# A change to a kernel

A Trainium2 kernel in raw Bass. Each change is traced through the code before it is run; then its result is given, and at the end why.

## The inputs

From the reference program:

~~~python
D_MODEL = 2048
BATCH = 1
SEQ = 256
DEPTH = 1
MIX_WIDTH = D_MODEL
ATTN_HEAD_DIM = 64
ATTN_WIDTH = MIX_WIDTH // 2
ATTN_HEADS = ATTN_WIDTH // ATTN_HEAD_DIM
DILATION_PATTERNS = ((128, 1), (512, 4), (2048, 16))
QBLK = 128
GLA_WIDTH = MIX_WIDTH - ATTN_WIDTH
GLA_HEADS = 4
GLA_KEY_WIDTH = GLA_WIDTH // 2
GLA_HEAD_DK = GLA_KEY_WIDTH // GLA_HEADS
GLA_HEAD_DV = GLA_WIDTH // GLA_HEADS
GLA_GATE_RANK = 16
GLA_GATE_TAU = 16.0
GLA_CHUNK = 64
FFN_HIDDEN = -(-(8 * D_MODEL) // (3 * 256)) * 256
REL_BUCKETS = 32
REL_MAX_DISTANCE = 1024
NORM_EPS = 1e-6
IN_SIZES = (ATTN_WIDTH, ATTN_WIDTH, ATTN_WIDTH,
            GLA_KEY_WIDTH, GLA_KEY_WIDTH, GLA_WIDTH, GLA_WIDTH, 2 * GLA_GATE_RANK)
IN_WIDTH = 3 * ATTN_WIDTH + 2 * GLA_KEY_WIDTH + 2 * GLA_WIDTH + 2 * GLA_GATE_RANK
RET_HEADS = 4
RET_QK_DIM = 64
RET_V_DIM = 128
RET_WIDTH = RET_HEADS * RET_V_DIM
RET_CHUNK = 128
RET_COLS = 2 * RET_HEADS * RET_QK_DIM + 2 * RET_WIDTH
RWKV_HEADS = 8
RWKV_A_RANK = 96
def setup_inputs(seed=0):
    out = dict(first_inputs(seed))
    for name, value in second_inputs(seed + 1).items():
        if name != "x":
            out[name + "_2"] = value
    return out
def setup_inputs(seed=0):
    import zlib
    import numpy as np
    out = dict(_drawn_inputs(seed))
    spreads = {}
    factors = {'attn_norm_w': 2.85,
     'gla_gate_b_fwd': 4.306,
     'gla_gate_b_bwd': 4.354,
     'gla_norm_w': 6.629,
     'ffn_norm_w': 3.98,
     'rwkv_w_up_2': 64.0,
     'rwkv_a0_2': 8.0,
     'rwkv_k_k_2': 200.0,
     'rwkv_k_a_2': 8.0,
     'rwkv_ln_w_2': 64.0,
     'rwkv_ln_b_2': 200.0,
     'ffn_conv_b_2': 31.779,
     'norm_mix_2': 4.142,
     'norm_ffn_2': 12.69}
    for name, (base, spread) in spreads.items():
        noise = np.random.default_rng([zlib.crc32(name.encode()), seed]).standard_normal(out[name].shape)
        drawn = base * np.exp(spread * noise) if base else spread * noise
        out[name] = __import__('jax').numpy.asarray(drawn.astype(out[name].dtype))
    for name, factor in factors.items():
        out[name] = (out[name] * factor).astype(out[name].dtype)
    return out
~~~

## The kernel

This version passes the check below. Parts that the changes do not touch are left out, as marked.

~~~python
from contextlib import ExitStack
import math
import numpy as np
import concourse.bass as bass
from concourse import mybir
ALU = mybir.AluOpType
ACT = mybir.ActivationFunctionType
AX = mybir.AxisListType.X
F32 = mybir.dt.float32
R32 = mybir.dt.float32r
ds = bass.ds
P = 128
S = 256
ST = S // P
D = 2048
# ... lines 16 to 23 left out
GRANK = 16
# ... lines 25 to 35 left out
CH = 64
NCH = S // CH
LOADS = 4
UK, UN = 4, 512
# ... lines 40 to 97 left out
class Kit:
    def __init__(self, nc, ctx, ins, at):
        self.nc, self.ins, self.at = nc, ins, at
# ... lines 101 to 120 left out
        self.stat = sb("stat", [P, 64])
        self.modT = sb("modT", [P, 2 * KT])
        self.modcols = sb("modcols", [P, 6 * D // P])
        self.ps = ctx.enter_context(nc.psum_tensor("ps", [P, 8, 512], F32))
        self.weights_in = [self.sem(f"weights_in{i}") for i in range(LOADS)]
        self.w_hi, self.w_lo, self.a_hi, self.a_lo = (
            self.sem(n) for n in ("weights_hi", "weights_lo", "act_hi", "act_lo"))
        self.ada_w = [self.sem("ada_w0"), self.sem("ada_w1")]
        self.ada_acc, self.ada_sum, self.ada_out = (self.sem("ada_" + n) for n in ("acc", "sum", "out"))
        self.weights_used = self.sem("weights_used")
        self.pair_free = [self.sem(f"pair_free{i}") for i in range(2)]
        self.dve_order = self.sem("dve_order")
        self.act_order = self.sem("act_order")
        self.loaded = self.sem("loaded")
        self.x_added, self.added = self.sem("x_added"), 0
        self.down_sums, self.down_out = self.sem("down_sums"), 0
# ... lines 137 to 175 left out
    def cols(self, name, k):
        return self.col[:, COLS[name] + k:COLS[name] + k + 1]
    def dve(self, ins):
        self.dve_steps += 1
        ins.then_inc(self.dve_order, 1)
        self.nc.vector.wait_ge(self.dve_order, self.dve_steps)
# ... lines 182 to 185 left out
def flat(ap):
    return ap.rearrange("p a b -> p (a b)")
def load(kit, sp, l, i, src, split=None):
    if l >= LOADS:
        sp.wait_ge(kit.w_lo, (2 * (l - LOADS) + 2 if split is None else split) + 16 * i)
# ... lines 191 to 201 left out
def split_hi(kit, act, n, i, m=None):
    m = n if m is None else m
    act.wait_ge(kit.weights_in[(m // 2) % LOADS], 16 * (m // (2 * LOADS) + 1) + 32 * i)
    if n >= SPLITS:
        act.wait_ge(kit.weights_used, n - SPLITS + 1 + 16 * i)
    raw = raw_half(kit, m)
    kit.nc.scalar.activation(kit.slots(n, i)[0], raw, ACT.Copy).then_inc(kit.w_hi, 1)
def split_lo(kit, dve, n, i, m=None):
    dve.wait_ge(kit.w_hi, n + 1 + 16 * i)
    raw = raw_half(kit, n if m is None else m)
    hi, lo = kit.slots(n, i)
    kit.nc.vector.tensor_tensor(lo, raw, hi.bitcast(F32), ALU.subtract).then_inc(kit.w_lo, 1)
def multiply_block(kit, pe, x, form, j, n0, i, use, mid=None):
# ... lines 215 to 218 left out
    for u in range(8):
        n = n0 + u
        w_hi, w_lo = kit.slots(n, i)
        pe.wait_ge(kit.w_lo, n + 1 + 16 * i)
        for kk in range(2):
            k = 2 * u + kk
            a = kk * UN
            for m in range(3):
                for q in ((0, 1) if form == "rows" else (0, 2, 1, 3)):
# ... lines 228 to 240 left out
                    ins = nc.tensor.matmul(out, lhsT=lhsT, rhs=rhs, start=start and m == 0,
                                           stop=(k == KT - 1 and m == 2), skip_group_check=True)
        ins.then_inc(kit.weights_used, 1)
        if mid and u == 0:
            mid()
def run_turns(eng, start, turns, body):
# ... lines 247 to 249 left out
    elif turns - start == 1:
        body(start)
def bring_root(kit, col=33):
    kit.nc.scalar.activation(kit.stat[:, col:col + 1], kit.c("ones")[:, 0:1], ACT.Sqrt)
def rms_root(kit, act, r):
    act.wait_ge(kit.n_mean, r + 1)
    kit.nc.scalar.activation(kit.stat[:, 19:20], kit.stat[:, 19:20], ACT.Sqrt).then_inc(kit.n_rms, 1)
class Final:
    def __init__(self, kit, weight, down, wide, out):
# ... lines 259 to 264 stand in the diff
                                       ).then_inc(self.s_final, 1)
    def weighted(self, dve, t, n):
# ... lines 267 to 272 stand in the diff
        kit.nc.vector.reciprocal(stat[:, 20 + t:21 + t], stat[:, 18 + t:19 + t]).then_inc(kit.s_recip, 1)
        dve.wait_ge(kit.s_recip, 3 + t)
    def added(self, dve, n):
        kit, nc, stat = self.kit, self.kit.nc, self.kit.stat
        if n == 0:
            dve.wait_ge(kit.loaded, self.down.loaded)
            self.weighted(dve, 0, n)
        elif n == 2:
            dve.wait_ge(self.down.s_square, 3)
            kit.dve(nc.vector.tensor_reduce(stat[:, 16:17], stat[:, 0:3], AX, ALU.add))
            nc.vector.tensor_scalar(stat[:, 18:19], stat[:, 16:17], 1.0 / D, NORM_EPS, ALU.mult, ALU.add
# ... lines 284 to 303 stand in the diff
        kit.nc.scalar.activation(at, at, ACT.Sqrt).then_inc(kit.n_rms, 1)
    def scale(self, act, t):
        wide = self.wide[t][:, :]
        act.wait_ge(self.kit.s_recip, 3 + t)
        act.wait_ge(self.s_wide, 1 + t)
        self.kit.nc.scalar.activation(wide, wide, ACT.Copy, scale=self.kit.stat[:, 20 + t:21 + t]).then_inc(self.s_finals, 1)
# ... lines 310 to 315 stand in the diff
        x = self.kit.x
        sp.wait_ge(self.s_finals, 1)
# ... lines 318 to 330 stand in the diff
def spread(kit, out, col):
    return kit.nc.tensor.transpose(out, col.broadcast_to([P, P]), kit.c("ident"))
def turn_sums(kit, acc, bank):
    for q in range(8):
        step = kit.nc.tensor.transpose(kit.ps[:, bank + q // 4, (q % 4) * P:(q % 4 + 1) * P], acc[:, q * P:(q + 1) * P],
                                       kit.c("ident"))
    return step
def reduce_sums(kit, a, bank):
    return kit.nc.vector.tensor_reduce(kit.modcols[:, ds(a, 8)], kit.ps[:, bank:bank + 2, :].rearrange(
        "p b (q n) -> p (b q) n", n=P), AX, ALU.add)
def add_bias(kit, a, count):
    b = COLS["b_ada_2"] + a
    cols = kit.modcols[:, a:a + count]
    kit.dve(kit.nc.vector.tensor_tensor(cols, cols, kit.col[:, b:b + count], ALU.add))
class Ada:
    def __init__(self, kit, w, acc, free=None):
        self.kit, self.w, self.acc, self.free = kit, w, acc, free
    def load(self, sp, lead, j, m):
        kit = self.kit
# ... lines 350 to 359 left out
        nc, kit = self.kit.nc, self.kit
# ... lines 361 to 373 left out
    def sums(self, pe, lead, j, bank=6):
        nc, kit = self.kit.nc, self.kit
# ... lines 376 to 382 left out
    def turned(self, pe, lead, j, bank=6):
        kit = self.kit
# ... lines 385 to 388 left out
    def reduced(self, dve, lead, j, bank=6):
        kit = self.kit
        dve.wait_ge(kit.ada_sum, lead + j)
        reduce_sums(kit, 8 * (lead - 1) + 8 * j, bank).then_inc(kit.ada_out, 1)
    def copy(self, dve, lead, j, bank=6):
        kit = self.kit
# ... lines 395 to 407 left out
def multiply_part(kit, pe, part, n, u, x_hi, x_lo, begun=None):
    nc, j = kit.nc, part.j
    w_hi, w_lo = kit.slots(n)
    per = UNIT // part.width
    for step in range(3 * per):
# ... lines 413 to 424 left out
        for q in ((0, 1) if part.form == "rows" else (0, 2, 1, 3)):
# ... lines 426 to 437 left out
            ins = nc.tensor.matmul(out, lhsT=lhsT, rhs=rhs, start=start and m == 0, stop=ends and m == 2,
                                   skip_group_check=True)
    ins.then_inc(kit.weights_used, 1)
def small_vectors(kit):
    ins = kit.ins
# ... lines 443 to 473 left out
class FirstMixer:
# ... lines 475 to 483 left out
        self.kit, self.mem, ins = kit, mem, kit.ins
# ... lines 485 to 509 left out
        for half in range(2):
# ... lines 511 to 525 left out
        kit.units = n
        kit.pairs = counts
# ... lines 528 to 571 left out
        self.R = t("token_scale", 112, [P, S])
        self.sc = t("attn_sc", 105, [P, 3, 4, ST])
        self.last = t("gla_last", 105.25, [P, 2, GH * NCH])
# ... lines 575 to 604 left out
    def sync(self, sp):
        kit, ins, nc = self.kit, self.kit.ins, self.kit.nc
# ... lines 607 to 611 left out
        for c in range(4):
            if c < 2:
                raw = kit.raw[:, c, :].rearrange("p (k n) -> p k n", k=UK)
                for h in range(2):
                    cols = slice(c * UN + h * UN // 2, c * UN + (h + 1) * UN // 2)
# ... lines 617 to 620 left out
            else:
                cols = slice(c * UN, (c + 1) * UN)
# ... lines 623 to 635 left out
        for l in range(4, len(srcs)):
# ... lines 637 to 657 left out
            if l == 52:
                sp.wait_ge(self.s_O, GH)
                for c in range(4):
                    cols = slice(c * UN, (c + 1) * UN)
# ... lines 662 to 668 left out
        kit = self.kit
# ... lines 670 to 672 left out
        elif k in (2, 6, 8, 12):
# ... lines 674 to 683 left out
        kit, nc = self.kit, self.kit.nc
# ... lines 685 to 716 left out
    def turn_pack(self, pe, n):
        kit = self.kit
        if n:
            pe.wait_ge(self.s_col, n)
        _, w, _ = self.packs[n]
# ... lines 722 to 728 left out
        kit, nc, ps = self.kit, self.kit.nc, self.kit.ps
# ... lines 730 to 800 left out
    def logits(self, pe, h):
        kit, nc, ps = self.kit, self.kit.nc, self.kit.ps
# ... lines 803 to 808 left out
        q, k, _ = self.qkv[h // 8]
# ... lines 810 to 817 left out
        kit, nc, ps = self.kit, self.kit.nc, self.kit.ps
# ... lines 819 to 827 left out
        kit, nc, ps = self.kit, self.kit.nc, self.kit.ps
# ... lines 829 to 844 left out
        bank, half = {(0, 0): (5, 0), (1, 1): (5, 1), (1, 0): (6, 0), (0, 1): (6, 1), (0, 2): (4, 0), (1, 2): (7, 0)}[d, n]
# ... lines 846 to 849 left out
        return self.kit.nc.tensor.matmul(self.update(d, n), lhsT=self.krow[pb:pb + CH, d, t, h * GK:(h + 1) * GK],
                                         rhs=self.gv[pb:pb + CH, t, h * GV:(h + 1) * GV], start=True, stop=True)
    def gla_products(self, pe, h):
        kit, nc, ps = self.kit, self.kit.nc, self.kit.ps
# ... lines 854 to 884 left out
        kit, nc, ps = self.kit, self.kit.nc, self.kit.ps
# ... lines 886 to 891 left out
        for both in zip(lower, upper):
# ... lines 893 to 899 left out
        kit = self.kit
# ... lines 901 to 904 left out
        kit, nc = self.kit, self.kit.nc
# ... lines 906 to 920 left out
        kit, nc, ps = self.kit, self.kit.nc, self.kit.ps
        stat = kit.stat
# ... lines 923 to 1033 left out
        kit, nc = self.kit, self.kit.nc
        half = int(p.name[-1]) * UN
# ... lines 1036 to 1050 left out
        kit = self.kit
# ... lines 1052 to 1056 left out
        kit, nc = self.kit, self.kit.nc
# ... lines 1058 to 1072 left out
    def pack_out(self, dve, n):
        _, w, at = self.packs[n]
        dve.wait_ge(self.s_packT, n + 1)
        self.kit.nc.vector.tensor_copy(self.kit.col[:, at:at + w], self.kit.ps[:, 6, 0:w]).then_inc(self.s_col, 1)
    def scaled_out(self, dve, p):
        kit, nc = self.kit, self.kit.nc
# ... lines 1079 to 1085 left out
        R = self.R[:, :].unsqueeze(1).broadcast_to([P, 4, S])
# ... lines 1087 to 1096 left out
        kit, nc = self.kit, self.kit.nc
# ... lines 1098 to 1103 left out
    def vector_side(self, dve, n):
        kit, nc, ps, stat = self.kit, self.kit.nc, self.kit.ps, self.kit.stat
# ... lines 1106 to 1121 left out
        if n == self.STACK + 1:
            lo = slice(2 * 2 * GRANK, P)
# ... lines 1124 to 1176 left out
        for half in range(2):
# ... lines 1178 to 1197 left out
        kit, nc = self.kit, self.kit.nc
# ... lines 1199 to 1201 left out
        kit, nc, ps = self.kit, self.kit.nc, self.kit.ps
# ... lines 1203 to 1214 left out
    def gates(self, dve, n):
        kit, nc = self.kit, self.kit.nc
        A, B, G, last = self.A, self.B, self.G, self.last
# ... lines 1218 to 1257 left out
        kit, nc, ps = self.kit, self.kit.nc, self.kit.ps
# ... lines 1259 to 1274 left out
        kit, nc = self.kit, self.kit.nc
# ... lines 1276 to 1282 left out
        kit, nc = self.kit, self.kit.nc
# ... lines 1284 to 1301 left out
    def glu_hi(self, act, n):
        kit, nc, stat = self.kit, self.kit.nc, self.kit.stat
# ... lines 1304 to 1311 left out
        if off < 2 and 0 <= c < 4:
            for k in range(4 * c + 2 * off, 4 * c + 2 * off + 2):
                act.wait_ge(self.s_g2T, k + 1)
                nc.scalar.activation(self.x_hi2[:, k, :], kit.ps[:, 4 + k % 4, 0:S], ACT.Identity,
                                     scale=kit.cols("ffn_norm_w", k)).then_inc(self.s_g2hi, 1)
# ... lines 1317 to 1319 left out
        if n == self.R2 + 4:
            act.wait_ge(self.s_R, 2)
            nc.scalar.activation(self.R[:, :], kit.ps[:, 7, 0:S], ACT.Copy).then_inc(self.s_Rout, 1)
    def glu_lo(self, dve, n):
        kit, nc, stat = self.kit, self.kit.nc, self.kit.stat
# ... lines 1325 to 1342 left out
class Glu:
    def __init__(self, kit, mixer, ada, act_out, tmp, w_gate, w_up, head_next):
        self.kit, self.mixer, self.ada, self.tmp, self.head_next = kit, mixer, ada, tmp, head_next
        self.w_gate, self.w_up, self.outf = w_gate, w_up, flat(act_out)
        self.first, self.uses, self.lead = kit.units, list(kit.pairs), kit.ada_groups
# ... lines 1348 to 1351 left out
        kit.units = self.first + 16 * self.turns
        kit.pairs = [u + self.turns for u in self.uses]
        self.down = None
# ... lines 1355 to 1363 left out
        kit, first = self.kit, self.first
# ... lines 1365 to 1375 left out
    def tensor(self, pe):
        kit, mixer, first, uses = self.kit, self.mixer, self.first, self.uses
        x = mixer.x_hi2, mixer.x_lo2
        def body(i, j, _, summed):
            mid = (lambda: self.ada.turned(pe, self.lead, j)) if summed else None
            if isinstance(i, int) and i == 0:
                for pair in range(2):
                    part = Part("T", None, 0, pair, 8, ())
                    pe.wait_ge(kit.pair_free[pair], uses[pair] + 1)
                    for u in range(8):
# ... lines 1386 to 1388 left out
                        pe.wait_ge(kit.w_lo, n + 1)
# ... lines 1390 to 1399 left out
        kit, first = self.kit, self.first
# ... lines 1401 to 1411 left out
    def vector(self, dve):
        kit, nc, first, uses = self.kit, self.kit.nc, self.first, self.uses
        R = self.mixer.R[:, :].unsqueeze(1).broadcast_to([P, 4, S])
        by_token = lambda ap: ap.rearrange("p (m s) -> p m s", m=4)
        pair = lambda j: by_token(flat(kit.ps[:, 2 * j:2 * j + 2, :]))
        def body(i, j, half, summed):
            for s in range(16):
# ... lines 1419 to 1426 left out
                if s == 8:
                    if begun:
                        dve.wait_ge(self.mixer.s_Rout, 2)
                    dve.wait_ge(kit.weights_used, first + 8 + 16 * i)
                    nc.vector.tensor_tensor(by_token(self.tmp), pair(0), R, ALU.mult).then_inc(kit.pair_free[0], 1)
            if half is None:
                self.down.first_lo(dve)
            dve.wait_ge(kit.weights_used, first + 16 + 16 * i)
            nc.vector.tensor_tensor(pair(1), pair(1), R, ALU.mult).then_inc(self.s_up, 1)
            dve.wait_ge(self.s_up, 1 + i)
            dve.wait_ge(self.s_silu, 1 + i)
            nc.vector.tensor_tensor(self.outf[:, ds(4 * S * i, 4 * S)], self.tmp, flat(kit.ps[:, 2:4, :]), ALU.mult
                                    ).then_inc(kit.pair_free[1], 1)
        self.in_turns(dve, body)
class Down:
    def __init__(self, kit, w, w_tiles, actT, head_next, final_w, final_src, ring, gate=None, ada=None, accs=(),
                 weighted=None, ext=None):
        self.kit, self.w, self.w_tiles, self.actT, self.head_next = kit, w, w_tiles, actT, head_next
        self.final_w, self.final_src, self.gate, self.ada, self.accs = final_w, final_src, gate, ada, accs
        self.hi, self.lo = ring
# ... lines 1447 to 1455 stand in the diff
            self.s_y = kit.sem("x_weighted")
        self.s_square = kit.sem("square_sums" if weighted else "square_sums_2")
        self.final = self.next = None
        self.ext = ext
        self.lead = kit.ada_groups
        kit.ada_groups += len(accs)
        self.pairs = list(kit.pairs)
        kit.units = self.first + 2 * w_tiles
# ... lines 1464 to 1470 stand in the diff
                body(k, 0)
            return
        lead, turns = self.w_tiles % 8, self.w_tiles // 8
        for k in range(lead):
            body(k, 0)
# ... lines 1476 to 1478 left out
        for k in range(self.w_tiles - 8, self.w_tiles - 4):
            body(k, 0)
    def order(self, p):
        at = 2 * self.w_tiles - 8
        return divmod(p, 2) if p < at else (self.w_tiles - 4 + (p - at) % 4, (p - at) // 4)
    def source(self, p):
        if p >= 2 * self.w_tiles:
            return self.first + p
        k, half = self.order(p)
        return self.first + 2 * k + half
    def tail(self):
        return range(2 * self.w_tiles - 8, 2 * self.w_tiles)
    def sync(self, sp):
        kit, first, w_tiles = self.kit, self.first, self.w_tiles
        sp.wait_ge(kit.ada_sum, self.lead)
        sp.dma_start(self.final_w[:, :], self.final_src).then_inc(kit.loaded, 16)
# ... lines 1495 to 1516 left out
    def tensor(self, pe):
        kit, nc, first, w_tiles = self.kit, self.kit.nc, self.first, self.w_tiles
        R = len(self.hi)
        def unit(p, k, half, i):
            n = first + p
            w_hi, w_lo = kit.slots(n, i)
# ... lines 1523 to 1526 left out
            pe.wait_ge(kit.w_lo, n + 1 + 16 * i)
            for t in ((1, 0) if begun else range(ST)):
# ... lines 1529 to 1531 left out
                for m in range(3):
                    for q in range(2):
                        wh, wl = (x[:, q * UN:(q + 1) * UN] for x in (w_hi, w_lo))
                        lhsT, rhs = ((h, wh), (h, wl), (l, wh))[m]
                        ins = nc.tensor.matmul(kit.ps[:, 4 * t + 2 * half + q, :], lhsT=lhsT, rhs=rhs,
                                               start=(k == 0 and m == 0), stop=ends and m == 2, skip_group_check=True)
            ins.then_inc(kit.weights_used, 1)
# ... lines 1539 to 1542 left out
        tail = self.tail()
        def products(p, t, quarters):
            k, half = self.order(p)
            w_hi, w_lo = self.slot(p)
            h, l = (x[k % R][:, t * P:(t + 1) * P] for x in (self.hi, self.lo))
            for m, (lhsT, w) in enumerate(((h, w_hi), (h, w_lo), (l, w_hi))):
                for q in quarters:
# ... lines 1550 to 1555 stand in the diff
            ins = products(p, 0, range(2))
            if p in (tail[3], tail[7]):
                ins.then_inc(kit.down_sums, 1)
        for p in tail[:4]:
            products(p, 1, range(2)).then_inc(kit.weights_used, 1)
# ... lines 1561 to 1568 stand in the diff
            return tuple(w[:, x, :] for w in self.ext)
        return self.kit.slots(self.first + p)
    def tail_hi(self, act, p):
        kit, n, m = self.kit, self.first + p, self.source(p)
        x = p - (2 * self.w_tiles - 4)
# ... lines 1574 to 1576 left out
        if x == 0:
            act.wait_ge(kit.a_lo, self.k_lo + self.w_tiles)
        act.wait_ge(kit.weights_in[(m // 2) % LOADS], 16 * (m // (2 * LOADS) + 1))
        kit.nc.scalar.activation(self.ext[0][:, x, :], raw_half(kit, m), ACT.Copy).then_inc(kit.w_hi, 1)
    def next_hi(self, act, u):
        kit, n = self.kit, self.first + 2 * self.w_tiles + u
        act.wait_ge(kit.weights_in[(n // 2) % LOADS], 16 * (n // (2 * LOADS) + 1))
        act.wait_ge(kit.weights_used, self.first + 2 * self.w_tiles - 4)
        kit.nc.scalar.activation(kit.slots(n)[0], raw_half(kit, n), ACT.Copy).then_inc(kit.w_hi, 1)
    def tail_lo(self, dve, p):
        kit, n, m = self.kit, self.first + p, self.source(p)
# ... lines 1588 to 1591 left out
        hi, lo = (w[:, x, :] for w in self.ext)
        dve.wait_ge(kit.w_hi, n + 1)
        kit.nc.vector.tensor_tensor(lo, raw_half(kit, m), hi.bitcast(F32), ALU.subtract).then_inc(kit.w_lo, 1)
    def ada_sums(self, pe, a, q0=0, q1=8):
        kit = self.kit
# ... lines 1597 to 1604 left out
        kit, count, a = self.kit, len(self.accs), 8 * self.lead
# ... lines 1606 to 1611 left out
    def first_hi(self, act):
        for k in range(4):
            self.kit.nc.scalar.activation(self.hi[k], self.act_tile(k, 0), ACT.Copy).then_inc(self.kit.a_hi, 1)
# ... lines 1615 to 1617 left out
    def lo_tile(self, dve, k, i):
        kit, R = self.kit, len(self.hi)
# ... lines 1620 to 1624 left out
    def scalar(self, act):
        kit, nc, first, w_tiles = self.kit, self.kit.nc, self.first, self.w_tiles
        R = len(self.hi)
        def tile(k, i):
            if k >= 4:
                act.wait_ge(kit.weights_used, first + max(0, 2 * (k - R) + 2) + 16 * i)
            nc.scalar.activation(self.hi[k % R], self.act_tile(k, i), ACT.Copy).then_inc(kit.a_hi, 1)
# ... lines 1632 to 1650 left out
    def squares(self, act, n):
        kit, nc, at = self.kit, self.kit.nc, n
        a, b, t = self.ENDS[n]
        act.wait_ge(kit.x_added, self.added + n + 1)
        nc.scalar.activation(self.sums_of(n), kit.x[:, t, a:b], ACT.Square, accum_out=kit.stat[:, at:at + 1]
                             ).then_inc(self.s_square, 1)
        if self.weighted:
            y, junk = self.weighted
            act.wait_ge(self.s_y, n + 1)
            nc.scalar.activation(junk[:, t, a:b], y[:, t, a:b], ACT.Square, accum_out=kit.stat[:, 6 + at:7 + at]
                                 ).then_inc(self.s_square, 1)
    def vector(self, dve):
        kit, nc, first, w_tiles = self.kit, self.kit.nc, self.first, self.w_tiles
# ... lines 1664 to 1667 left out
        def unit(p, i, tail=False):
            if tail:
# ... lines 1670 to 1672 left out
            if steps:
                units = 2 * w_tiles - 15
# ... lines 1675 to 1677 left out
        def body(k, i):
            for p in (2 * k, 2 * k + 1):
                unit(p, i)
            self.lo_tile(dve, k + 4, i)
        self.in_turns(dve, body)
        for p in self.tail():
            if p + AHEAD < 2 * w_tiles:
                unit(p, 0, True)
        for n in range(len(self.ENDS)):
            self.add(dve, n)
            if n == 4 and not self.last:
                split_lo(kit, dve, first + 2 * w_tiles, 0)
            if self.final:
                self.final.added(dve, n)
            elif n == 2:
                self.next.recip_early(dve)
    def add(self, dve, n):
        kit, nc = self.kit, self.kit.nc
# ... lines 1696 to 1705 stand in the diff
        nc.vector.tensor_tensor(x, sums, x, ALU.add).then_inc(kit.x_added, 1)
        if self.weighted:
            dve.wait_ge(kit.loaded, self.loaded)
            dve.wait_ge(kit.x_added, self.added + n + 1)
            nc.vector.tensor_tensor(self.weighted[0][:, t, a:b], x, self.final_w[:, a:b], ALU.mult
                                    ).then_inc(self.s_y, 1)
class Turned:
    PIECES = (0, UN // 2), (UN // 2, UN), (UN, 2 * UN), (2 * UN, 3 * UN), (3 * UN, 4 * UN)
    def __init__(self, kit, rows, scaled, r, x_hi, x_lo, tmp, mod):
        self.kit, self.rows, self.scaled, self.r = kit, rows, scaled, r
        self.x_hi, self.x_lo, self.tmp, self.mod = x_hi, x_lo, tmp, mod
        self.before, self.pieces = KT * kit.turned, len(self.PIECES) * kit.turned
# ... lines 1718 to 1726 left out
        self.kit.nc.scalar.activation(out, src, ACT.Copy, scale=r).then_inc(self.kit.s_scaled[0], 1)
    def scale_early(self, act):
        kit = self.kit
# ... lines 1730 to 1737 left out
        kit = self.kit
        for n, (a, _) in enumerate(self.PIECES):
# ... lines 1740 to 1749 left out
        kit = self.kit
        pe.wait_ge(kit.s_scaled[0], self.pieces + 2)
        kit.nc.tensor.transpose(kit.ps[:, 4 + k, 0:P], self.scaled[0][:, 0, k * P:(k + 1) * P], kit.c("ident"))
    def hi(self, act, k):
        kit, nc, m = self.kit, self.kit.nc, self.mod
# ... lines 1755 to 1760 left out
    def lo(self, dve, k):
        kit, nc, m = self.kit, self.kit.nc, self.mod
# ... lines 1763 to 1771 left out
def wait_parts(kit, pe, turned, n, kk, m):
    if m == 0:
        pe.wait_ge(kit.s_xhi, turned.before + kk + 1)
        pe.wait_ge(kit.w_hi, n + 1)
    elif m == 1:
        pe.wait_ge(kit.s_xlo, turned.before + kk + 1)
    else:
        pe.wait_ge(kit.w_lo, n + 1)
def multiply_tiles(kit, pe, part, n, u, x_hi, x_lo, begun=None):
    nc, j = kit.nc, part.j
    w_hi, w_lo = kit.slots(n)
    spans = part.spans or [(q * P, (q + 1) * P) for q in range(4)]
    for step in range(6):
# ... lines 1785 to 1790 left out
        for q in ((0, 1) if part.form == "rows" else (0, 2, 1, 3)):
# ... lines 1792 to 1803 left out
            ins = nc.tensor.matmul(out, lhsT=lhsT, rhs=rhs, start=start and m == 0, stop=ends and m == 2,
                                   skip_group_check=True)
    ins.then_inc(kit.weights_used, 1)
class SecondMixer:
# ... lines 1808 to 1814 left out
    def __init__(self, kit, base, y, down):
        self.kit, ins = kit, kit.ins
        self.down, self.weighted, self.squares_in = down, down.s_y, down.s_square
# ... lines 1818 to 1832 left out
        for half in range(2):
# ... lines 1834 to 1836 left out
        for half, groups in enumerate(((2, 0), (3, 1))):
# ... lines 1838 to 1842 left out
        self.first = kit.units
# ... lines 1844 to 1852 left out
        kit.units = self.first + n
        kit.pairs = counts
# ... lines 1855 to 1860 left out
        (self.s_ups, self.s_mix, self.s_code, self.s_z, self.s_sw, self.s_sa, self.s_gate, self.s_gout,
         self.s_t1, self.s_G, self.s_Gm, self.s_eG, self.s_eGm) = (
            sem(n) for n in ("ups_in", "unmixed", "codes", "low_products", "decay_gate", "a_gate", "gate",
# ... lines 1864 to 1895 left out
        scaled = [t(f"m2_scaled{c}", 68 + 4 * c, [P, ST, UN]) for c in range(4)]
# ... lines 1897 to 1906 left out
        self.v, self.gate, self.bonus = t("rw_v", 80, T4), t("rw_gate", 84, T4), t("rw_bonus", 88, T4)
# ... lines 1908 to 1944 left out
        for half, at in enumerate(self.MOBA):
# ... lines 1946 to 1958 left out
    def sync(self, sp):
        kit, ins, nc = self.kit, self.kit.ins, self.kit.nc
# ... lines 1961 to 1968 left out
        for l in range(4, len(srcs)):
# ... lines 1970 to 1995 left out
            if l == 54:
                sp.wait_ge(self.s_rwout, 1)
                for c in range(4):
                    cols = slice(c * UN, (c + 1) * UN)
# ... lines 2000 to 2006 left out
    def tensor(self, pe):
        kit, nc = self.kit, self.kit.nc
# ... lines 2009 to 2017 left out
        for p in self.parts:
# ... lines 2019 to 2021 left out
            for u in range(p.units):
# ... lines 2023 to 2037 left out
                hi, lo = zip(*(self.unit_operand(p, u, kk) for kk in range(2)))
# ... lines 2039 to 2043 left out
        for u in range(p.units):
            hi, lo = zip(*(self.unit_operand(p, u, kk) for kk in range(2)))
            self.last_units(p, u, hi, lo, 1)
    def last_units(self, p, u, hi, lo, t):
        kit = self.kit
        w_hi, w_lo = kit.slots(self.first + p.start + u)
# ... lines 2050 to 2060 left out
    def unit_operand(self, p, u, kk):
        k = 2 * u + kk
        if p.name.startswith("out0"):
            hi, lo = self.mout[k] if k < 4 else (self.ohi[:, k - 4, :], self.olo[:, k - 4, :])
        elif p.name.startswith("out1"):
            hi, lo = self.mout[4 + k] if k < 4 else (self.yhi[:, k - 4, :], self.ylo[:, k - 4, :])
        else:
            hi, lo = self.x_hi[:, k, :], self.x_lo[:, k, :]
# ... lines 2069 to 2086 left out
        kit, stat = self.kit, self.headstat[:, 1, :]
# ... lines 2088 to 2096 left out
        kit, nc, ps = self.kit, self.kit.nc, self.kit.ps
# ... lines 2098 to 2202 left out
        kit, nc, ps = self.kit, self.kit.nc, self.kit.ps
# ... lines 2204 to 2217 left out
    def products(self, pe, kind):
        kit, nc, ps = self.kit, self.kit.nc, self.kit.ps
        lhs, rhs = ((self.bet, self.kap), (self.kap, self.bet), (self.kt, self.kap), (self.bet, self.rt),
                    (self.kt, self.rt))[kind]
        if kind < 2:
            pe.wait_ge(self.s_rows, 6 + 2 * kind)
        elif kind == 2:
            pe.wait_ge(self.s_ev, 2)
        elif kind == 4:
            pe.wait_ge(self.s_ev, 3)
        base = (6, 4)[kind % 2]
        for t in range(ST):
            for m in range(4):
                o = t * 4 * CH + m * CH
                for par in range(2):
                    hb = RWN * par
                    for c, rows in enumerate(self.CHUNKS):
                        a = t * P + c * CH
                        ins = nc.tensor.matmul(ps[self.x_rows(c, par, t) if kind == 1 else rows, base + par, o:o + CH],
                                               lhsT=lhs[hb:hb + RWN, m, a:a + CH], rhs=rhs[hb:hb + RWN, m, a:a + CH],
                                               start=True, stop=True)
        ins.then_inc(self.s_pr, 1)
# ... lines 2240 to 2251 left out
        kit, nc, ps = self.kit, self.kit.nc, self.kit.ps
# ... lines 2253 to 2263 left out
        bank, a = ((4, 0), (5, 0), (5, 0), (5, 4 * CH))[2 * g + t]
# ... lines 2265 to 2271 left out
        bank, a = ((6, 0), (7, 0), (7, 0), (7, 2 * CH))[2 * g + t]
# ... lines 2273 to 2295 left out
        both = behind is not None and behind < 8
# ... lines 2297 to 2327 left out
        kit, nc, ps = self.kit, self.kit.nc, self.kit.ps
# ... lines 2329 to 2346 left out
        kit, nc, ps = self.kit, self.kit.nc, self.kit.ps
# ... lines 2348 to 2369 left out
        kit, nc, ps = self.kit, self.kit.nc, self.kit.ps
# ... lines 2371 to 2712 left out
    def vector_side(self, dve, n):
# ... lines 2714 to 2733 left out
        if p is not None and p.name in ("low", "k", "r", "v"):
            i = ("low", "k", "r", "v").index(p.name)
            dve.wait_ge(self.s_mix, i + 1)
            for q in range(4):
                rows, out, _, mu = self.mix_target(p, q)
# ... lines 2739 to 2755 left out
    def added_out(self, dve, p):
# ... lines 2757 to 2761 left out
        sums = kit.ps[:, 2 * p.j:2 * p.j + 2, :]
# ... lines 2763 to 2766 left out
    def added_last(self, dve, t):
# ... lines 2768 to 2773 left out
        sums, x = kit.ps[:, 2 * p.j + t, :], kit.x[:, t, p.col:p.col + UN]
# ... lines 2775 to 2839 left out
    def rwkv_solve(self, dve, n):
# ... lines 2841 to 2843 left out
        products = lambda bank: flat(ps[:, bank:bank + 2, :]).rearrange("p (k c) -> p k c", c=CH)
        X, XT = every(self.X[:, :, :, :]), every(self.XT[:, :, :, :])
# ... lines 2846 to 2866 left out
        if step is not None:
# ... lines 2868 to 2871 left out
            if step < 8 and g == 0:
                for t in range(ST):
                    X = self.block_half(self.X[:, 0, t, :], step, 0)
                    nc.vector.tensor_tensor(X, X, blocks(ps[:, 6 + t, 0:2 * CH]), ALU.subtract)
            elif step < 8:
                X = self.block_half(whole(self.X), step, 0)
# ... lines 2878 to 2993 left out
    def moba(self, dve, n):
# ... lines 2995 to 3021 left out
        if h is not None:
            dve.wait_ge(self.s_mhi, h + 1)
            hi, lo = self.mout[h]
# ... lines 3025 to 3029 left out
class ConvGlu:
    BEGUN, GROUP = 6, 38
    def __init__(self, kit, base, mixer, w, head_next):
# ... lines 3033 to 3037 left out
        scaled = [t(f"conv_scaled{c}", at, [P, ST, UN]) for c, at in enumerate((60, 32, 36, 92))]
# ... lines 3039 to 3127 left out
    def scalar(self, act):
# ... lines 3129 to 3135 left out
        def body(i):
            for j in range(2):
                for u in range(8):
# ... lines 3139 to 3145 left out
                    if (j, u) == (1, 3):
                        act.wait_ge(kit.pair_free[0], uses[0] + 2 + i)
                        nc.scalar.activation(flat(y[:, 0, :, :]), flat(y[:, 0, :, :]), ACT.Silu).then_inc(self.s_silu, 1)
# ... lines 3149 to 3151 left out
                act.wait_ge(kit.weights_used, first + 8 * (j + 1) + 16 * i)
# ... lines 3153 to 3224 left out
def program(nc, ins, at, out):
    with ExitStack() as ctx:
# ... lines 3227 to 3252 left out
        lo = [t(f"down_lo{n}", a, [P, S], R32)[:, :] for n, a in enumerate((104, 105, 110, 111))]
        down = Down(kit, ins["w_down"][0], F1 // P, actT, second_head, fin, ins["final_norm_w"].partition_broadcast(P),
                    (tiles("down_hi", 44) + [first.x_hi2[:, k, :] for k in range(8)],
                     lo + [first.x_lo2[:, k, :] for k in range(8)]), ada=ada, accs=accs,
                    weighted=(y, junk), ext=spare("down", 0))
        glu.down = down
        with nc.Block() as block:
            @block.gpsimd
            def _(pool):
                pool.wait_ge(kit.weights_used, down.first)
                pool.wait_ge(kit.w_hi, down.first + AHEAD)
                pool.wait_ge(kit.pair_free[1], down.pairs[1] + 1)
                pool.wait_ge(kit.loaded, 16)
                kit.clear_sems()
            second = SecondMixer(kit, base, y, down)
            conv = ConvGlu(kit, base, second, ins["w_ffn_up_2"][0], wide_head(ins["w_ffn_down_2"][0]))
            fin2 = t("final_w2", 60, [P, D])
            down2 = Down(kit, ins["w_ffn_down_2"][0], F2 // P, conv.actT, None, fin2,
                         ins["norm_final_2"].partition_broadcast(P),
                         (tiles("down2_hi", 88) + ring(conv.x_hi), tiles("down2_lo", 68) + ring(conv.x_lo)),
                         conv.gate, ext=spare("down2", 20))
# ... lines 3274 to 3279 stand in the diff
                glu.sync(sp)
                down.sync(sp)
                kit.wait_cleared(sp)
                second.sync(sp)
                conv.sync(sp)
                down2.sync(sp)
                final.sync(sp)
            @block.tensor
            def _(pe):
                first.tensor(pe)
                glu.tensor(pe)
                down.tensor(pe)
                kit.wait_cleared(pe)
                second.tensor(pe)
                conv.tensor(pe)
                down2.tensor(pe)
            @block.scalar
            def _(act):
                first.scalar(act)
                glu.scalar(act)
                down.scalar(act)
                kit.wait_cleared(act)
                second.scalar(act)
                conv.scalar(act)
                down2.scalar(act)
                final.scalar(act)
            @block.vector
            def _(dve):
                first.vector(dve)
                glu.vector(dve)
                down.vector(dve)
                kit.wait_cleared(dve)
                second.vector(dve)
                conv.vector(dve)
                down2.vector(dve)
                final.vector(dve)
# ... lines 3316 to 3333 left out
~~~

## The check

Each version is built for the chip and then run in the instruction-level simulator with its race detector on. The run must end, and the outputs must be finite and agree with the reference within bounds. A version can fail by a data race, a semaphore race, a deadlock, NaN or inf, wrong values, a read of memory that it has not written, or a refusal by the build. The simulator fills memory that was never written with NaN and refuses most reads of bytes that still belong to an earlier tile.

## Change 1, to the kernel above

~~~diff
--- before.py
+++ after.py
@@ -259,6 +259,7 @@
         self.kit, self.weight, self.down, self.wide, self.out = kit, weight, down, wide, out
         self.s_wide, self.s_final, self.s_finals = kit.sem("final_weighted"), kit.sem("final_rows"), kit.sem("final_wide")
         self.s_stored = kit.sem("stored")
+    LAST = (2 * UN, 2 * UN + UN // 2), (2 * UN + UN // 2, 3 * UN + UN // 2), (3 * UN + UN // 2, 4 * UN)
     def scaled(self, dve, t, a, b):
         nc, x = self.kit.nc, self.kit.x[:, t, a:b]
         nc.vector.scalar_tensor_tensor(x, x, self.kit.stat[:, 20 + t:21 + t], self.weight[:, a:b], ALU.mult, ALU.mult
@@ -267,6 +268,11 @@
         dve.wait_ge(self.kit.x_added, self.down.added + n + 1)
         self.kit.nc.vector.tensor_tensor(self.wide[t][:, :], self.kit.x[:, t, 0:2 * UN], self.weight[:, 0:2 * UN], ALU.mult
                                          ).then_inc(self.s_wide, 1)
+    def pool(self, pool):
+        pool.wait_ge(self.kit.loaded, self.down.loaded)
+        pool.wait_ge(self.kit.x_added, self.down.added + 4)
+        pool.tensor_tensor(self.wide[1][:, :], self.kit.x[:, 1, 0:2 * UN], self.weight[:, 0:2 * UN], ALU.mult
+                           ).then_inc(self.s_wide, 1)
     def recip(self, dve, t):
         kit, stat = self.kit, self.kit.stat
         dve.wait_ge(kit.n_rms, 2 + t)
@@ -284,20 +290,18 @@
                                     ).then_inc(kit.n_mean, 1)
             self.recip(dve, 0)
             self.scaled(dve, 0, 2 * UN, 4 * UN)
-        elif n == 4:
-            self.weighted(dve, 1, 3)
-        elif n == 5:
-            dve.wait_ge(self.down.s_square, 5)
-            kit.dve(nc.vector.tensor_reduce(stat[:, 17:18], stat[:, 3:5], AX, ALU.add))
+        elif n == 6:
+            dve.wait_ge(self.down.s_square, 6)
+            kit.dve(nc.vector.tensor_reduce(stat[:, 17:18], stat[:, 3:6], AX, ALU.add))
             kit.dve(nc.vector.tensor_scalar(stat[:, 17:18], stat[:, 17:18], 1.0 / D, NORM_EPS, ALU.mult, ALU.add))
     def vector(self, dve):
         kit, nc, stat = self.kit, self.kit.nc, self.kit.stat
-        dve.wait_ge(self.down.s_square, 6)
-        nc.vector.scalar_tensor_tensor(stat[:, 19:20], stat[:, 5:6], 1.0 / D, stat[:, 17:18], ALU.mult, ALU.add
+        dve.wait_ge(self.down.s_square, 7)
+        nc.vector.scalar_tensor_tensor(stat[:, 19:20], stat[:, 6:7], 1.0 / D, stat[:, 17:18], ALU.mult, ALU.add
                                        ).then_inc(kit.n_mean, 1)
         self.recip(dve, 1)
-        for q in (2, 3):
-            self.scaled(dve, 1, q * UN, (q + 1) * UN)
+        for a, b in self.LAST:
+            self.scaled(dve, 1, a, b)
     def root(self, act, t):
         kit, at = self.kit, self.kit.stat[:, 18 + t:19 + t]
         act.wait_ge(kit.n_mean, 2 + t)
@@ -310,6 +314,8 @@
     def scalar(self, act):
         self.root(act, 1)
         self.scale(act, 1)
+        act.wait_ge(self.s_finals, 2)
+        self.store(act, 1, 0, 2 * UN, self.wide[1][:, :])
     def store(self, sp, t, a, b, src):
         sp.dma_start(self.out[0, t * P:(t + 1) * P, a:b], src).then_inc(self.s_stored, 16)
     def sync(self, sp):
@@ -318,13 +324,10 @@
         self.store(sp, 0, 0, 2 * UN, self.wide[0][:, :])
         sp.wait_ge(self.s_final, 1)
         self.store(sp, 0, 2 * UN, 4 * UN, x[:, 0, 2 * UN:4 * UN])
-        sp.wait_ge(self.s_final, 2)
-        self.store(sp, 1, 2 * UN, 3 * UN, x[:, 1, 2 * UN:3 * UN])
-        sp.wait_ge(self.s_finals, 2)
-        self.store(sp, 1, 0, 2 * UN, self.wide[1][:, :])
-        sp.wait_ge(self.s_final, 3)
-        self.store(sp, 1, 3 * UN, 4 * UN, x[:, 1, 3 * UN:4 * UN])
-        sp.wait_ge(self.s_stored, 16 * 5)
+        for n, (a, b) in enumerate(self.LAST):
+            sp.wait_ge(self.s_final, 2 + n)
+            self.store(sp, 1, a, b, x[:, 1, a:b])
+        sp.wait_ge(self.s_stored, 16 * 6)
 def keep_busy(kit, count, bank=7, col=0):
     for _ in range(count):
         kit.nc.tensor.transpose(kit.ps[:, bank, col:col + P], kit.c("ident"), kit.c("ident"))
@@ -1447,9 +1450,11 @@
         self.first, self.k_lo = kit.units, kit.act_splits
         kit.act_splits += w_tiles
         self.last = head_next is None
+        if self.last:
+            self.ENDS = self.ENDS[:5] + ((3 * UN, 3 * UN + UN // 2, 1), (3 * UN + UN // 2, 4 * UN, 1))
         self.added, self.out = kit.added, kit.down_out
         kit.added += len(self.ENDS)
-        kit.down_out += 3
+        kit.down_out += 4 if self.last else 3
         self.loaded = kit.loads(1)
         self.weighted = weighted
         if weighted:
@@ -1464,7 +1469,7 @@
     ENDS = tuple((a, b, t) for t in range(ST) for a, b in ((0, 2 * UN), (2 * UN, 3 * UN), (3 * UN, 4 * UN)))
     def sums_of(self, n):
         a, b, t = self.ENDS[n]
-        return flat(self.kit.ps[:, 4 * t + a // UN:4 * t + b // UN, :])
+        return flat(self.kit.ps[:, 4 * t:4 * t + 4, :])[:, a:b]
     def in_turns(self, eng, body):
         if self.accs:
             for k in range(self.w_tiles - 4):
@@ -1550,6 +1555,15 @@
                     ins = nc.tensor.matmul(kit.ps[:, 4 * t + 2 * half + q, :], lhsT=lhsT, rhs=w[:, q * UN:(q + 1) * UN],
                                            start=False, stop=k == w_tiles - 1 and m == 2, skip_group_check=True)
             return ins
+        def halves(p, c):
+            k, half = self.order(p)
+            w_hi, w_lo = self.slot(p)
+            cols = slice(UN + c * UN // 2, UN + (c + 1) * UN // 2)
+            h, l = (x[k % R][:, P:2 * P] for x in (self.hi, self.lo))
+            for m, (lhsT, w) in enumerate(((h, w_hi), (h, w_lo), (l, w_hi))):
+                ins = nc.tensor.matmul(kit.ps[:, 4 + 2 * half + 1, c * UN // 2:(c + 1) * UN // 2], lhsT=lhsT, rhs=w[:, cols],
+                                       start=False, stop=k == w_tiles - 1 and m == 2, skip_group_check=True)
+            return ins
         for p in tail:
             pe.wait_ge(kit.a_lo, self.k_lo + self.order(p)[0] + 1)
             pe.wait_ge(kit.w_lo, first + p + 1)
@@ -1561,8 +1575,15 @@
         for p in tail[4:]:
             ins = products(p, 1, (0,))
         ins.then_inc(kit.down_sums, 1)
-        for p in tail[4:]:
-            products(p, 1, (1,)).then_inc(kit.weights_used, 1)
+        if self.last:
+            for p in tail[4:]:
+                ins = halves(p, 0)
+            ins.then_inc(kit.down_sums, 1)
+            for p in tail[4:]:
+                halves(p, 1).then_inc(kit.weights_used, 1)
+        else:
+            for p in tail[4:]:
+                products(p, 1, (1,)).then_inc(kit.weights_used, 1)
     def slot(self, p):
         x = p - (2 * self.w_tiles - 4)
         if x >= 0:
@@ -1696,10 +1717,10 @@
         a, b, t = self.ENDS[n]
         if n == 3:
             dve.wait_ge(kit.weights_used, self.first + 2 * self.w_tiles - 4)
-        elif n == 5:
+        elif n == len(self.ENDS) - 1:
             dve.wait_ge(kit.weights_used, self.first + 2 * self.w_tiles)
         else:
-            dve.wait_ge(kit.down_sums, self.out + (1, 2, 2, 0, 3)[n])
+            dve.wait_ge(kit.down_sums, self.out + (1, 2, 2, 0, 3, 4)[n])
         sums, x = self.sums_of(n), kit.x[:, t, a:b]
         if self.gate is not None:
             kit.dve(nc.vector.tensor_tensor(sums, sums, self.gate[:, a:b], ALU.mult))
@@ -3274,6 +3295,9 @@
             conv.down, down.next, second.next = down2, second, conv
             final = Final(kit, fin2, down2, [t(f"final_wide{n}", 8 + 4 * n, [P, 2 * UN]) for n in range(ST)], out)
             down2.final = final
+            @block.gpsimd
+            def _(pool):
+                final.pool(pool)
             @block.sync
             def _(sp):
                 first.sync(sp)
~~~

### Trace

1. The diff, in order.
- `LAST` holds column pieces 1024:1280, 1280:1792 and 1792:2048 for the second row tile.
- `Final.pool` is a GpSimd multiply of `x` and `weight` into `wide[1]`. It waits on `loaded` and `x_added` and increments `s_wide`.
- `added` loses the DVE multiply at n 4. The partial statistic moves to n 6 and reads stat 3:6.
- `vector` waits for `s_square` 7, reads stat column 6 and loops over `LAST`.
- `scalar` gains a store from ACT. `sync` stores three pieces, and the total is 16*6.
- `Down.__init__` gives the last Down seven `ENDS` and four `down_out` counts.
- `sums_of` flattens four banks and then slices.
- `halves` issues 256-column matmuls on the second row tile. The tail issues `halves(p, 0)`, one `down_sums`, then `halves(p, 1)`.
- `add` waits on the table `(1, 2, 2, 0, 3, 4)`, and its last entry waits on `weights_used`.
- A second `@block.gpsimd` function calls `final.pool`.

2. The new GpSimd operands. `wide[1]`, `x` and `weight` are SBUF tiles of [128, 1024] float32, so no PSUM operand reaches GpSimd. `weight` is `fin2`, whose bytes land with `kit.loaded`, and the function waits for `self.down.loaded`. `x[:, 1, 0:1024]` is final after add(3), the fourth increment, and `x_added >= added + 4` covers it. `scaled` later writes only columns 1024 and above, so no writer disturbs the read.

3. Could GpSimd write `wide[1]` (12 to 16 KiB) too early? The old DVE write followed add(4), while the second-quarter products of `tail[4:]` were still pending, so their operands could not lie there. The new write follows add(3), which waited for `weights_used >= first + 2W - 4`. The pending PE work reads the same weight slots and ring operands as before, but now also columns 0:512 of those slots, for the `(0,)` products; these likely lie clear of `wide[1]` too. ACT then waits for `s_wide >= 2` before scaling in place, and that closes the read side.

4. Can two engines incrementing `s_wide` confuse the waits? DVE issues `weighted(dve, 0, 0)` before add(3), and GpSimd increments only after add(3) has raised `x_added`. VectorE has a strict FIFO queue, and `kit.dve` waits on later DVE work come between the two. The value 1 belongs to DVE and 2 to GpSimd. `scale(act, 0)` waits for 1 and `scale(act, 1)` for 2, which matches.

5. Statistics. Rows 1 pieces are n 3 to 6, giving stat columns 3, 4, 5 and 6. `added(6)` waits for six squares and sums 3:6, that is columns 3, 4 and 5. `vector` waits for seven and adds column 6. The last Down has `weighted=None`, so it does not write 6 + n. The loop calling `squares` is left out; the printed lines do not show its bound.

6. Stores. There are two for row tile 0, one from ACT and three from `LAST`, six in all, so 96 is reachable. `s_final` is 1 after row tile 0 and 2, 3, 4 after the pieces; `2 + n` gives 2, 3, 4. The ACT store waits for `s_finals >= 2`, so its own scaling has completed.

7. The counts of `down_sums`. `tail[3]` and `tail[7]` on row tile 0 give out+1 and out+2. The `(0,)` quarter loop gives out+3, and the last `halves(p, 0)` gives out+4. The table sends n 4 to 3 and n 5 to 4. n 6 equals `len(self.ENDS) - 1` and waits for `first + 2W`, which the four `halves(p, 1)` increments reach. For the earlier Down, `len - 1` is 5, as before. No count hangs.

8. Addresses in `sums_of`. For n 5, a, b, t = 1536, 1792, 1. The flat slice of banks 4 to 7 at 1536:1792 is bank 7, columns 0:256. For n 6 it is bank 7, columns 256:512. Every element is covered.

9. Which bank does `halves` write? With at = 2W - 8, `tail[4:]` is p = at+4 .. at+7, so `order` returns half = (p - at)//4 = 1. The output is `ps[:, 4 + 2 * half + 1, ...]`, bank 7. c = 0 writes columns 0:256, and c = 1 writes columns 256:512 of the same bank. Its weight columns are 512:768 and 768:1024, so the values are right.

10. Is anything ordering DVE's use of bank 7 against the c = 1 matmuls? PE runs `ins.then_inc(kit.down_sums, 1)` and goes directly on with `for p in tail[4:]: halves(p, 1).then_inc(kit.weights_used, 1)`: 4 units of 3 matmuls into bank 7, with no wait between. DVE add(5) waits only for `down_sums >= out + 4`. It then runs the gate `tensor_tensor(sums, sums, ...)`, a read and write of bank 7 columns 0:256, followed by `tensor_tensor(x, sums, x, ALU.add)`. ACT's `squares(act, 5)` also writes `sums_of(5)` in bank 7 after `x_added`. Neither waits for `weights_used` at `first + 2W`.

11. Do disjoint columns save it? The Trainium skill's page on PSUM says that a TensorE write and a VectorE or ScalarE access to one bank and quadrant collide even at disjoint columns, with wrong data and an error; ordering must be by bank and quadrant. Both accesses span all 128 partitions, so all four quadrants are shared. Before the change the last pieces were whole banks: add(4) used bank 6 while PE wrote bank 7, and add(5) waited for all PE work. The split within bank 7 removed that separation.

12. Could timing always keep them apart? DVE may still be in add(4) when out+4 arrives, but nothing makes it finish later than the twelve c = 1 matmuls. The pair is unordered in every build of this code.

13. Weighing. The second gpsimd function in one block is a builder matter that the printed lines do not settle. The GpSimd write, counts, stores and statistics close on their printed waits. The fault expected first is the bank 7 conflict between `halves(p, 1)` on PE and add(5) on DVE. The forecast is a race report on that PSUM bank.

Verdict before the run: it fails with a data race (chance of passing: 12 in 100).

### Result

The version failed with a data race.

~~~text
PsumBankConflict: PSUM bank conflict (core 0): DVE READ(ps) and the earlier PE WRITE(ps) both use PSUM bank 7, partitions 0-31, and nothing orders them: the earlier instruction is PE instruction #16801 and engine DVE is only synchronized with PE instructions through #16789.
Prior Instruction I-15558 :  PE Matmult out=[dt.float32@ps_set+3840:[[4096, 128], [1, 256]]] in=[dt.float32r@down2_last_hi_229_set+3840:[[4096, 128], [1, 256]], dt.float32r@down2_lo3_228_set+128:[[256, 128], [1, 128]]] start_tensor_calc=False stop_tensor_calc=True tile_size=(128, 128) tile_position=(0, 0)  update:S[weights_used]++1
Current Instruction I-22300 : DVE TensorTensor wait:S[down_sums]>=7 out=[dt.float32@ps_set+3584:[[4096, 128], [1, 256]]] in=[dt.float32@ps_set+3584:[[4096, 128], [1, 256]], dt.float32@gate2_row_210_set+1536:[[2048, 128], [1, 256]]] op=AluOpType.mult  update:S[dve_order]++1
~~~

## Trying a fix

Steps 10 and 11 found it: PE #16801, the first `halves(p, 1)` unit's end, is unordered with add(5), whose `down_sums` 7 covers PE only through #16789. Both halves must wait for `weights_used`. Likewise, add(6) must wait for `squares(5)`, which writes bank 7 from ACT.

~~~diff
--- before.py
+++ after.py
@@ -1718,8 +1718,10 @@
         if n == 3:
             dve.wait_ge(kit.weights_used, self.first + 2 * self.w_tiles - 4)
-        elif n == len(self.ENDS) - 1:
+        elif n >= 5:
             dve.wait_ge(kit.weights_used, self.first + 2 * self.w_tiles)
+            if n == 6:
+                dve.wait_ge(self.s_square, 6)
         else:
-            dve.wait_ge(kit.down_sums, self.out + (1, 2, 2, 0, 3, 4)[n])
+            dve.wait_ge(kit.down_sums, self.out + (1, 2, 2, 0, 3)[n])
         sums, x = self.sums_of(n), kit.x[:, t, a:b]
         if self.gate is not None:
~~~

Both bank 7 pieces now follow the last matmul, and add(6) follows ACT's write of `sums_of(5)`. `squares(5)` needs only add(5)'s `x_added`, so the new wait closes no cycle; `squares(6)` already follows add(6). The GpSimd product, finer squares and stores stay. The fourth `down_sums` increment has no waiter but keeps its count. The remaining risk is the left-out loop over `squares`: a bound of six would leave `s_square` short of seven. Chance of passing: 80 in 100.

The patched version passed the check.

The run confirms that the patched version runs clean in the simulator; it was not run on a chip. The patch cures the fault and gives up add(5)'s overlap with `halves(p, 1)`; the `down_sums` increment on the last `halves(p, 0)` now serves no printed wait. No run tested the `s_square` wait alone. "the first `halves(p, 1)` unit's end" is false: `stop_tensor_calc=True` needs k == w_tiles - 1, so it is the last unit's.

## Why change 1 failed

The deciding rule is that PSUM is kept apart by bank and quadrant, not by column; it stands in the Trainium skill's PSUM page. Before the change the last two pieces had a bank each, and the last waited for all the PE work.

A chip would be harmed whenever the accesses overlap: the page reports a collision error and wrong reads or dropped writes.

The trace in hindsight. The forecast was right. Steps 9 to 11 decided it: bank 7 for both halves, "4 units of 3 matmuls" left unordered, and the bank rule.

One slip, in step 2: "are SBUF tiles of [128, 1024] float32". `fin2` is `[P, D]`, 128 by 2048, and `kit.x` is indexed by row tile and reaches column 2048. `wide[1]` is 1024 wide as a tile, while for the other two only the operand slices are. The outcome does not depend on it.

Steps 10 and 11 set DVE and ACT only against PE. They miss that ACT's write in `squares(5)` and DVE's add(6) share bank 7 as well. The fix adds a wait for that pair, but no run reported it.

Step 5 left the bound of the `squares` loop open, and step 13 left open the second `@block.gpsimd` function. The patched version keeps both and passes. Its wait for seven squares is met, so the loop reaches seven, and the build accepts the second function.

Step 3 infers from the old write order that no pending operand lies in `wide[1]`, since part of the placement is left out. The pass supports that inference.

To carry over. When a change splits a PSUM accumulation so that one engine drains the first part early, check which bank and quadrants the remaining matmuls still write. Disjoint columns of one bank and quadrant do not separate TensorE from a VectorE or ScalarE access. They do not separate VectorE from ScalarE either.
